# A change to a kernel

A Trainium2 kernel in raw Bass. Each change is traced through the code before it is run; then its result is given, and at the end why.

## The inputs

From the reference program:

~~~python
D_MODEL = 1024
BATCH = 1
SEQ = 1024
DEPTH = 1
MEM_LEN = 256
CONV_CH = D_MODEL // 4
CONV_K = 3
DIFF_HEADS = 4
DIFF_QK_DIM = D_MODEL // 16
DIFF_V_DIM = 2 * DIFF_QK_DIM
MEM_HEADS = 4
MEM_HEAD_DIM = D_MODEL // 16
DIFF_QK_TOTAL = DIFF_HEADS * 2 * DIFF_QK_DIM
DIFF_V_TOTAL = DIFF_HEADS * DIFF_V_DIM
MEM_TOTAL = MEM_HEADS * MEM_HEAD_DIM
IN_WIDTH = 3 * CONV_CH + 2 * DIFF_QK_TOTAL + DIFF_V_TOTAL + MEM_TOTAL
MIX_WIDTH = CONV_CH + DIFF_V_TOTAL + MEM_TOTAL
IN_SPLITS = (CONV_CH, 2 * CONV_CH, 3 * CONV_CH,
             3 * CONV_CH + DIFF_QK_TOTAL,
             3 * CONV_CH + 2 * DIFF_QK_TOTAL,
             3 * CONV_CH + 2 * DIFF_QK_TOTAL + DIFF_V_TOTAL)
N_BUCKETS = 32
MAX_DISTANCE = 128
Q_BLOCK = 128
N_EXPERTS = 32
TOP_K = 4
D_EXPERT = D_MODEL
SWIGLU_ALPHA = 1.702
SWIGLU_LIMIT = 7.0
EXPERT_BLOCK = 128
EPS = 1e-5
NEG = -1e30
kernel_name = "hymba_conv_diffattn_mem_moe_block"
_drawn_inputs = setup_inputs
def setup_inputs(seed: int = 0) -> dict:
    key = jax.random.key(seed)
    ks = jax.random.split(key, 20)
    f32 = jnp.float32
    L, D = DEPTH, D_MODEL
    nrm = lambda k, shape, s: jax.random.normal(k, shape, f32) * s
    gain = lambda k, shape: 1.0 + 0.01 * jax.random.normal(k, shape, f32)
    return {
        "x": jax.random.normal(ks[0], (BATCH, SEQ, D), f32),
        "mem": jax.random.normal(ks[1], (BATCH, MEM_LEN, D), f32),
        "rel_bias": nrm(ks[2], (N_BUCKETS, DIFF_HEADS), 0.5),
        "attn_norm_g": gain(ks[3], (L, D)),
        "w_mix_in": nrm(ks[4], (L, D, IN_WIDTH), D ** -0.5),
        "conv_w": nrm(ks[5], (L, CONV_K, CONV_CH), CONV_K ** -0.5),
        "lambda_qk": nrm(ks[6], (L, 4, DIFF_QK_DIM), 0.1),
        "diff_subln_g": gain(ks[7], (L, DIFF_V_DIM)),
        "mem_norm_g": gain(ks[8], (L, D)),
        "w_mem_kv": nrm(ks[9], (L, D, 2 * MEM_TOTAL), D ** -0.5),
        "w_mix_out": nrm(ks[10], (L, MIX_WIDTH, D), MIX_WIDTH ** -0.5),
        "ffn_norm_g": gain(ks[11], (L, D)),
        "router_w": nrm(ks[12], (L, D, N_EXPERTS), D ** -0.5),
        "router_b": nrm(ks[13], (L, N_EXPERTS), 0.01),
        "w_gate_up": nrm(ks[14], (L, N_EXPERTS, D, 2 * D_EXPERT), D ** -0.5),
        "b_gate_up": nrm(ks[15], (L, N_EXPERTS, 2 * D_EXPERT), 0.01),
        "w_down": nrm(ks[16], (L, N_EXPERTS, D_EXPERT, D), D_EXPERT ** -0.5),
        "b_down": nrm(ks[17], (L, N_EXPERTS, D), 0.01),
        "final_norm_g": gain(ks[18], (D,)),
    }
def setup_inputs(seed=0):
    import zlib
    import numpy as np
    out = dict(_drawn_inputs(seed))
    spreads = {}
    factors = {'diff_subln_g': 19.639,
     'mem_norm_g': 23.475,
     'b_gate_up': 34.859,
     'b_down': 118.953,
     'final_norm_g': 193.134,
     'ffn_norm_g': 5.739,
     'router_b': 19.197}
    for name, (base, spread) in spreads.items():
        noise = np.random.default_rng([zlib.crc32(name.encode()), seed]).standard_normal(out[name].shape)
        drawn = base * np.exp(spread * noise) if base else spread * noise
        out[name] = __import__('jax').numpy.asarray(drawn.astype(out[name].dtype))
    for name, factor in factors.items():
        out[name] = (out[name] * factor).astype(out[name].dtype)
    return out
~~~

## The kernel

This version passes the check below. Parts that the changes do not touch are left out, as marked.

~~~python
import math
from contextlib import ExitStack
import numpy as np
import concourse.bass as bass
from concourse import mybir
f32 = mybir.dt.float32
f32r = mybir.dt.float32r
bf16 = mybir.dt.bfloat16
i32 = mybir.dt.int32
u32 = mybir.dt.uint32
ALU = mybir.AluOpType
ACT = mybir.ActivationFunctionType
AX = mybir.AxisListType
P = 128
D = 1024
S = 1024
KD = D // P
NT = S // P
HALF = 512
# ... lines 20 to 23 left out
UW = 256
EXPERTS = 32
TOPK = 4
# ... lines 27 to 31 left out
ALPHA = 1.702
LIMIT = 7.0
SCALE = QK ** -0.5
SLOTS = 12
PHASE1_SLOTS = 4
CAP = 256
# ... lines 38 to 40 left out
HI_SLOTS = 4
LEAD = 3
UNITS = (("g", 0, 0), ("g", 0, 1), ("u", 0, 0), ("u", 0, 1), ("g", 1, 0), ("g", 1, 1), ("u", 1, 0), ("u", 1, 1),
         ("d", 0, 0), ("d", 1, 0), ("d", 0, 1), ("d", 1, 1))
SHORT = P // 2
LIST = EXPERTS * S
LIST_PAD = P
ROWS = S + P
# ... lines 49 to 57 left out
def hymba_kernel(nc, a, out):
    ctx = ExitStack()
    with ctx:
        def sb(name, shape, dt=f32):
            return ctx.enter_context(nc.sbuf_tensor(name, shape, dt))
        def sem(name):
            return ctx.enter_context(nc.semaphore(name))
# ... lines 65 to 67 left out
        acc_d = nc.dram_tensor("residual_rows", (ROWS, D), f32, kind="Internal").ap()
        list_d = nc.dram_tensor("expert_lists", (LIST + LIST_PAD, 2), f32, kind="Internal").ap()
        with ExitStack() as early_ctx:
            def early_sb(name, shape):
                return early_ctx.enter_context(nc.sbuf_tensor(name, shape, f32r))
# ... lines 73 to 77 left out
            mem_r = early_sb("mem_there", [P, 3072])
            w_hi_r = early_sb("w_hi", [P, 2, KD * UW])
        ring = sb("weight_ring", [P, SLOTS, KD * UW])
        mixT = sb("mixT_hT", [P, KD, S])
        r_v = sb("region_v", [P, 4096])
        r_bias = sb("region_bias", [P, 4096])
        r_mem = sb("region_mem", [P, 3072])
        work = sb("work", [P, 6144])
        def final_tile(t):
            return ring[:, t // 2, D * (t % 2):D * (t % 2) + D]
        def slot(s):
            return ring[:, s, :].rearrange("p (k c) -> p k c", k=KD)
        def home(u):
            return (u + PHASE1_SLOTS) % SLOTS
        def arrived(u, it):
            before = 4 if home(u) < PHASE1_SLOTS else 0
            return it * 16 + 16 * (before + 1)
# ... lines 95 to 118 left out
        kmT = r_mem[:, 2048:2560].rearrange("p (c t) -> p c t", t=MEM)
        vm = r_mem[:, 2560:3072].rearrange("p (m n) -> p m n", m=2)
        wk = work[:, :].rearrange("p (s n) -> p s n", n=1024)
        xg = work[:, 0:BLOCKS * D].rearrange("p (b n) -> p b n", b=BLOCKS)
# ... lines 123 to 133 stand in the diff
        def w_low_part(u):
            at = home(u)
            if at < PHASE1_SLOTS:
                return w_lo_r[:, at, :]
# ... lines 138 to 141 left out
        ident = sb("ident", [P, P])
# ... lines 143 to 149 left out
        lam_in = r_mem[:, 0:4 * QK]
        lam = sb("lam", [P, 8])
        sub_g = sb("sub_g", [P, VD])
# ... lines 153 to 160 stand in the diff
        eps = sb("eps", [P, 1])
        limits = sb("limits", [P, 2])
        ssq = sb("ssq", [P, 10])
# ... lines 164 to 184 left out
        top_e = sb("top_e", [P, NT, TOPK])
# ... lines 186 to 191 left out
        iota_e = sb("iota_e", [P, EXPERTS])
        iota_ei = sb("iota_ei", [P, EXPERTS], i32)
        place = sb("place", [P, EXPERTS])
        dest_j = sb("dest_j", [P, TOPK, EXPERTS])
        dest_f = sb("dest_f", [P, NT, TOPK])
        dest_i = sb("dest_i", [P, NT, TOPK], i32)
        pay = sb("pay", [P, NT, TOPK, 2])
# ... lines 199 to 204 left out
        table_f = sb("table_f", [64, 3])
        table = sb("table", [3, 64], i32)
# ... lines 207 to 209 left out
        nothing = sb("nothing", [1, 1 + BLOCKS, 16])
        ps = ctx.enter_context(nc.psum_tensor("ps", [P, 8, 512], f32))
        names = (
# ... lines 213 to 215 left out
            "ms_done", "ms_max", "ms_exp", "ms_prob", "ms_turned", "ms_t_act", "ms_t_dve", "ms_av", "ms_out",
            "ds_done", "ds_read", "ds_exp", "ds_diff", "ds_turned", "ds_t_act", "ds_av", "ds_out", "ds_sq", "o_std_made",
            "e_y", "e_oT", "e_high", "e_split", "e_mix", "e_x2", "e_x2_sq", "e_xn", "e_hT", "e_hT_act", "e_hT_dve",
# ... lines 219 to 225 stand in the diff
        s = {n: sem(n) for n in names}
        s_x = [sem(f"x_in{n}") for n in range(10)]
# ... lines 228 to 233 stand in the diff
        s_final = [sem(f"final_in{n}") for n in range(NT)]
        s_fout = sem("final_out")
        s_gf = sem("final_gain_in")
        s_fsq = sem("final_std")
        s_fdone = sem("final_done")
# ... lines 239 to 255 left out
        def group_dest(g):
# ... lines 257 to 269 left out
            to, first = (qT, 3) if u < 5 else (kT, 5)
            return to[:, 2 * (u - first) + x, HALF * half:HALF * half + HALF]
        def group_source(g):
            bank = ps[:, g % 8, :]
# ... lines 274 to 313 left out
        def _(sp):
# ... lines 315 to 349 left out
            sp.dma_start(line_d[:, 0:S], line).then_inc(s["line_out"], 16)
            sp.wait_ge(s["consts_made"], 1)
            sp.dma_start(line_d[:, S:LINE], line_neg[:, :]).then_inc(s["line_out"], 16)
# ... lines 353 to 355 left out
            sp.dma_start(rows_d, bass.AP(line_d.tensor, P - 1, [[LINE, HEADS], [-1, P], [1, S]])).then_inc(s["rows_out"], 16)
# ... lines 357 to 365 left out
            def unit_source(e, u):
                side, c, half = UNITS[u]
                col = HALF * c + (D if side == "u" else 0)
                w = w_dn if side == "d" else w_gu
                return w[:, bass.ds(e, 1), 4 * half:4 * half + 4, col:col + HALF].rearrange("p e k n -> p (e k) n")
# ... lines 371 to 380 stand in the diff
            sp.wait_ge(s["ds_av"], NT * HEADS)
            sp.dma_start(ffn_g, a["ffn_norm_g"][0].partition_broadcast(P)).then_inc(s["gain_in"], 16)
            early = [u for u in range(SLOTS) if home(u) in (4, 5, 6, 7, 8, 9)]
            for i in range(NT + 1):
# ... lines 385 to 393 left out
                if i >= 1:
                    j = i - 1
                    sp.wait_ge(s["e_x2"], 2 * i)
                    sp.dma_start(acc_d[P * j:P * j + P, :], wk[:, j % 2, :]).then_inc(s["x2_out"], 16)
                    sp.wait_ge(s["e_xn"], i)
                    sp.dma_start(h_d[P * j:P * j + P, :], wk[:, 2 + j % 2, :]).then_inc(s[f"xn_out{j % 2}"], 16)
            sp.wait_ge(s["e_mix"], 2 * NT)
            sp.wait_ge(s["e_oT"], NT)
            load_biases()
            for u in range(SLOTS):
# ... lines 404 to 409 stand in the diff
            with sp.Fori(0, MAX_ITEMS // GROUP) as group:
                size_group = sp.value_load(table[2:3, bass.ds(group * GROUP + 2, 1)], min_val=0, max_val=CAP + 1)
                with sp.If(size_group > 0):
                    with sp.Fori(0, GROUP) as place_in:
                        k = group * GROUP + place_in
                        here = sp.value_load(table[2:3, bass.ds(k + 2, 1)], min_val=0, max_val=CAP + 1)
                        with sp.If(here > 0):
                            e = sp.value_load(table[0:1, bass.ds(k + 2, 1)], min_val=0, max_val=EXPERTS - 1)
                            for u in range(SLOTS):
                                sp.wait_ge(s["w_used"], k * 12 + (HI_SLOTS + u + 1))
                                sp.dma_start(unit_slot(u), unit_source(e, u)).then_inc(s_w[home(u)], 16)
            sp.wait_ge(s["all_added"], 1)
            for t in range(NT):
                sp.dma_start(final_tile(t), acc_d[P * t:P * t + P, :]).then_inc(s_final[t], 16)
                if t == 0:
                    sp.dma_start(wk[:, 5, :], a["final_norm_g"].partition_broadcast(P)).then_inc(s_gf, 16)
            for t in range(NT):
                sp.wait_ge(s_fdone, t + 1)
                sp.dma_start(out[0, P * t:P * t + P, :], final_tile(t)).then_inc(s_fout, 16)
            sp.wait_ge(s_fout, 16 * NT)
        @block.gpsimd
        def _(pool):
# ... lines 432 to 465 left out
            for i in range(NT):
# ... lines 467 to 469 left out
                for c in range(TOPK):
                    pool.indirect_dma_start(
                        list_d[:, :], bass.IndirectOffsetOnAxis(ap=dest_i[:, i, c:c + 1], axis=0),
                        pay[:, i, c, :], None).then_inc(s["listed"], 16)
            pool.wait_ge(s["listed"], 16 * NT * TOPK)
            pool.wait_ge(s["xn_out0"], 16 * NT // 2)
# ... lines 476 to 480 left out
            def gather(b, kind="full"):
                rows = rows_of(kind)
                pool.indirect_dma_start(
                    xg[rows, b, :], None, h_d[:, :],
                    bass.IndirectOffsetOnAxis(ap=idx_far.bitcast(i32)[rows, b, 0:1], axis=0)).then_inc(s_gather[b], 16)
            def scatter(b, kind="full"):
                rows = rows_of(kind)
                pool.indirect_dma_start(
                    acc_d[:, :], bass.IndirectOffsetOnAxis(ap=idx_now.bitcast(i32)[rows, b, 0:1], axis=0),
                    y_rows[rows, b, :], None, compute_op=ALU.add).then_inc(s_scatter[b], 16)
            load_list(slice(0, CAP))
            pool.wait_ge(s["idx_in"], 16)
# ... lines 493 to 498 stand in the diff
            pool.wait_ge(s["idx_moved"], 1)
            first = pool.value_load(table[1:2, 2:3], min_val=0, max_val=LIST + LIST_PAD - CAP)
            load_list(bass.ds(first, CAP))
# ... lines 502 to 506 left out
            for b in range(BLOCKS):
                pool.wait_ge(s_gather[b], 32)
# ... lines 509 to 514 stand in the diff
                    with pool.Fori(0, GROUP) as place_in:
                        it = group * GROUP + place_in
                        size_now = pool.value_load(table[2:3, bass.ds(it + 1, 1)], min_val=0, max_val=CAP + 1)
                        size_next = pool.value_load(table[2:3, bass.ds(it + 2, 1)], min_val=0, max_val=CAP + 1)
                        size_far = pool.value_load(table[2:3, bass.ds(it + 3, 1)], min_val=0, max_val=CAP + 1)
                        with pool.If(size_now > 0):
                            with pool.If(size_far > 0):
# ... lines 522 to 527 left out
                                by_second(pool, size_far, lambda kind: gather(1, kind),
                                          lambda: pool.dma_start(nothing[0:1, 0, :], ident[0:1, 0:16]).then_inc(s_gather[1], 16))
# ... lines 530 to 533 left out
                            by_second(pool, size_now, lambda kind: scatter(1, kind),
                                      lambda: pool.dma_start(nothing[0:1, 1, :], ident[0:1, 0:16]).then_inc(s_scatter[1], 16))
# ... lines 536 to 539 left out
                            with pool.If(size_next > 0):
# ... lines 541 to 545 left out
                                with pool.If(size_far > 0):
# ... lines 547 to 551 left out
                                    first = pool.value_load(table[1:2, bass.ds(it + 4, 1)], min_val=0,
# ... lines 553 to 560 left out
        def _(pe):
            def mm(o, l, r, first, last):
                return pe.matmul(o, l, r, start=first, stop=last)
# ... lines 564 to 663 left out
            NU = NT * HEADS
# ... lines 665 to 708 left out
            def mix_quarter(i, q):
# ... lines 710 to 712 left out
                to = ps[:, 2 * (i % 2) + q // 2, UW * (q % 2):UW * (q % 2) + UW]
# ... lines 714 to 720 left out
            for i in range(NT + 1):
# ... lines 722 to 748 left out
                if i < NT:
                    mix_quarter(i, 3).then_inc(s["e_mix"], 1)
                if i >= 1:
# ... lines 752 to 754 left out
                    for b in range(j + 1):
                        last = mm(rank_place, (tri if b == j else ones_b)[:, :], chosen_b[:, b, :], b == 0, b == j)
                    last.then_inc(s["e_rank"], 1)
            pe.wait_ge(s["e_rank_read"], NT)
# ... lines 759 to 766 stand in the diff
                    for k in range(4):
                        last = pe.transpose(ps[:, bank + half, P * k:P * k + P],
                                            xg[:, b, HALF * half + P * k:HALF * half + P * k + P], ident[:, :])
# ... lines 770 to 775 left out
            def use_unit(it, u, kinds):
                side, c, half = UNITS[u]
                high = w_high_part(u).rearrange("p (k n) -> p k n", k=4)
                low = w_low_part(u).rearrange("p (k n) -> p k n", k=4)
                rows = a_split if side == "d" else x_split
# ... lines 781 to 783 left out
                elif u == 0:
                    for b in range(len(kinds)):
                        pe.wait_ge(s_xlow[b], it + 1)
                    pe.wait_ge(s["picked"], it + 1)
                for b, kind in enumerate(kinds):
                    bank = ps[:, out_bank(side, c, b, kinds), :]
                    if half == 0:
# ... lines 791 to 794 left out
                                pe.wait_ge(s["silu_made"] if c == 0 else s["up_read"], it * 2 + 3)
                        else:
# ... lines 797 to 810 stand in the diff
                last.then_inc(s["w_used"], 1)
            def item(it, size_next, kinds):
# ... lines 813 to 833 left out
                    pe.sem_inc(s_xturned[1], 1)
                for u in range(10, SLOTS):
# ... lines 836 to 843 stand in the diff
                size_group = pe.value_load(table[2:3, bass.ds(group * GROUP + 1, 1)], min_val=0, max_val=CAP + 1)
                with pe.If(size_group > 0):
# ... lines 846 to 853 left out
        def _(act):
            def high_part(u):
                act.wait_ge(s_w[u % PHASE1_SLOTS], 16 * (u // PHASE1_SLOTS + 1))
# ... lines 857 to 861 left out
            for t in range(10):
                act.wait_ge(s_x[t], 16)
                act.activation(r_mem[:, 2 * S:2 * S + D], x_tile(t), ACT.Square, accum_out=ssq[:, t:t + 1]).then_inc(s["act_chain"], 1)
# ... lines 865 to 910 left out
            NU = NT * HEADS
# ... lines 912 to 919 left out
            for j in range(NU + 3):
# ... lines 921 to 940 left out
                if NU - 16 <= j < NU:
                    q, part = divmod(j - (NU - 16), 4)
                    cols = slice(HALF * part, HALF * part + HALF)
                    act.wait_ge(s_w[q], 16 * 4)
                    act.activation(w_out_hi(q)[:, cols], ring[:, q, cols], ACT.Copy).then_inc(s["wo_high"], 1)
# ... lines 946 to 949 left out
            def mix_high(i):
                if i >= 2:
                    act.wait_ge(s["e_mix"], 2 * (i - 1))
                high, _ = mix_parts(i)
                act.activation(high[:, 0:2, :], conv_b[:, :, P * i:P * i + P], ACT.Copy)
# ... lines 955 to 960 stand in the diff
                act.wait_ge(s["e_x2"], 2 * j + 2)
                act.activation(wk[:, 4, :], wk[:, j % 2, :], ACT.Square, accum_out=e_ssq[:, j:j + 1]).then_inc(s["act_chain"], 1)
                act.wait_ge(s["act_chain"], 10 + j + 1)
                act.activation(e_std[:, j:j + 1], e_ssq[:, j:j + 1], ACT.Sqrt, scale=1.0 / D, bias=eps[:, :]).then_inc(s["e_x2_sq"], 1)
                if j + 2 < NT:
                    mix_high(j + 2)
                act.wait_ge(s["e_hT"], j + 1)
# ... lines 968 to 973 stand in the diff
                    act.preload_act_table(ACT.Sqrt)
            act.preload_act_table(ACT.Sigmoid)
            act.wait_ge(s["limits_made"], 2)
            def high_unit(it, u):
                act.wait_ge(s_w[home(u)], arrived(u, it))
# ... lines 979 to 985 stand in the diff
                cols = rows_of(kind)
                for half in range(2):
                    ins = act.activation(x_split[:, 4 * half:4 * half + 4, b, 0, cols],
                                         ps[:, bank + half, :].rearrange("p (k t) -> p k t", t=P)[:, :, cols], ACT.Copy)
                ins.then_inc(s_xhigh[b], 1)
            def gate_rest(it, c, kinds):
                if "short" in kinds:
                    b = kinds.index("short")
                    act.wait_ge(s["w_used"], it * 12 + (HI_SLOTS + 4 * c + 2))
                    act.wait_ge(s["a_made"], it * 2 + (c + 1))
                    act.activation(gate_b[0:SHORT, b, :], ps[SHORT:P, out_bank("g", c, b, kinds), :], ACT.Copy).then_inc(s["rest_made"], 1)
            def up_rest(it, c, kinds):
                if "short" in kinds:
                    b = kinds.index("short")
                    act.wait_ge(s["w_used"], it * 12 + (HI_SLOTS + 4 * c + 4))
                    act.wait_ge(s["a_turned"], it * 2 + (c + 1))
                    act.activation(up_b[0:SHORT, b, :], ps[SHORT:P, out_bank("u", c, b, kinds), :], ACT.Copy).then_inc(s["rest_made"], 1)
            def sigmoids(it, c, kinds):
                act.wait_ge(s["w_used"], it * 12 + (HI_SLOTS + 4 * c + 2))
                act.wait_ge(s["a_made"], it * 2 + (c + 1))
                for b, kind in enumerate(kinds):
                    rows = rows_of(kind)
                    if kind == "short":
                        act.wait_ge(s["sum_made"], it * 6 + (2 * c + 1))
                    ins = act.activation(sig_b[rows, b, :], gate_b[rows, b, :] if kind == "short" else ps[:, out_bank("g", c, b, kinds), :],
# ... lines 1011 to 1013 left out
                for b, kind in enumerate(kinds):
                    rows = rows_of(kind)
                    ins = act.activation(sig_b[rows, b, :], sig_b[rows, b, :], ACT.Sigmoid, scale=-ALPHA, bias=limits[rows, 1:2])
                ins.then_inc(s["sig_made"], 1)
            def a_high(it, c, kinds):
                act.wait_ge(s["a_turned"], it * 2 + (c + 2))
                for b, kind in enumerate(kinds):
                    cols = rows_of(kind)
                    ins = act.activation(a_split[:, 4 * c:4 * c + 4, b, 0, cols],
                                         ps[:, turn_bank(c, b), :].rearrange("p (k t) -> p k t", t=P)[:, :, cols], ACT.Copy)
                ins.then_inc(s["a_high"], 1)
            def results(it, c, kinds):
# ... lines 1026 to 1030 left out
                cols = slice(HALF * c, HALF * c + HALF)
                for b, kind in enumerate(kinds):
                    if kind == "full":
                        ins = act.activation(y_rows[:, b, cols], ps[:, out_bank("d", c, b, kinds), :], ACT.Copy, scale=idx_now[:, b, 1:2])
                    else:
                        ins = act.activation(y_rows[0:SHORT, b, cols], ps[SHORT:P, out_bank("d", c, b, kinds), :], ACT.Copy)
                ins.then_inc(s["rest_made"] if "short" in kinds else s["y_made"], 1)
            def item(it, size_next, kinds):
# ... lines 1039 to 1054 left out
                high_unit(it, 10)
                high_unit(it, 11)
                a_high(it, 1, kinds)
# ... lines 1058 to 1064 stand in the diff
                    high_unit(it + 1, 2)
                for c in range(2):
                    results(it, c, kinds)
# ... lines 1068 to 1082 stand in the diff
            by_second(act, size_first, lambda kind: x_high(1, 0, kind, 2), lambda: act.sem_inc(s_xhigh[1], 1))
            with act.Fori(0, MAX_ITEMS // GROUP) as group:
                size_group = act.value_load(table[2:3, bass.ds(group * GROUP + 1, 1)], min_val=0, max_val=CAP + 1)
# ... lines 1086 to 1093 left out
            for t in range(NT):
                act.wait_ge(s_final[t], 16)
                act.activation(wk[:, 4, :], final_tile(t), ACT.Square, accum_out=e_ssq[:, t:t + 1]).then_inc(s["act_chain"], 1)
                act.wait_ge(s["act_chain"], 18 + t + 1)
                act.activation(e_std[:, t:t + 1], e_ssq[:, t:t + 1], ACT.Sqrt, scale=1.0 / D, bias=eps[:, :]).then_inc(s_fsq, 1)
        @block.vector
        def _(dve):
            chain = [0]
            def link(ins):
                chain[0] += 1
                ins.then_inc(s["dve_chain"], 1)
                dve.wait_ge(s["dve_chain"], chain[0])
# ... lines 1106 to 1112 left out
            for t in range(10):
# ... lines 1114 to 1116 left out
                if t in (3, 7):
                    half = t // 4
                    low_part(half)
                    cols = slice(HALF * half, HALF * half + HALF)
# ... lines 1121 to 1187 left out
            NU = NT * HEADS
# ... lines 1189 to 1211 left out
            for j in range(NU + 1):
# ... lines 1213 to 1217 left out
                if NU - 15 <= j <= NU:
                    q, part = divmod(j - (NU - 15), 4)
                    cols = slice(HALF * part, HALF * part + HALF)
# ... lines 1221 to 1227 left out
            def norm_heads(i):
# ... lines 1229 to 1232 left out
                dve.tensor_tensor(ov, ov, sub_g[:, :].unsqueeze(1).broadcast_to((P, HEADS, VD)), ALU.mult).then_inc(s["e_y"], 1)
# ... lines 1234 to 1237 left out
            def mix_low(i):
                dve.wait_ge(s["e_high"], i + 1)
                high, low = mix_parts(i)
                high = high.bitcast(f32)
                dve.tensor_tensor(low[:, 2:6, :], ps[:, 4, :].rearrange("p (h t) -> p h t", h=HEADS), high[:, 2:6, :], ALU.subtract)
                dve.tensor_tensor(low[:, 0:2, :], conv_b[:, :, P * i:P * i + P], high[:, 0:2, :], ALU.subtract)
                dve.tensor_tensor(low[:, 6:8, :], mixT[:, 6:8, P * i:P * i + P], high[:, 6:8, :], ALU.subtract).then_inc(s["e_split"], 1)
            norm_heads(0)
            mix_low(0)
            norm_heads(1)
# ... lines 1248 to 1258 stand in the diff
                dve.tensor_tensor(x_half, ps[:, 2 * (i % 2) + half, :], x_half, ALU.add).then_inc(s["e_x2"], 1)
            def choose(j):
                dve.wait_ge(s["e_log"], j + 1)
                dve.tensor_tensor(logits[:, :], ps[:, 7, 0:EXPERTS], router_b[:, :], ALU.add).then_inc(s["e_log_read"], 1)
# ... lines 1263 to 1268 left out
                for c in range(1, TOPK):
                    to = chosen_b[:, j, :] if c == TOPK - 1 else chosen[:, :]
                    ins = dve.scalar_tensor_tensor(out=to, in0=iota_e[:, :], scalar=top_e[:, j, c:c + 1], in1=chosen[:, :],
# ... lines 1272 to 1274 left out
                    else:
                        ins.then_inc(s["e_chosen"], 1)
# ... lines 1277 to 1279 left out
            def destinations(j):
                ranks_read(j)
                link(dve.scalar_tensor_tensor(out=place[:, :], in0=iota_e[:, :], scalar=float(S), in1=place[:, :], op0=ALU.mult, op1=ALU.add))
                for c in range(TOPK):
                    ins = dve.scalar_tensor_tensor(out=dest_j[:, c, :], in0=iota_e[:, :], scalar=top_e[:, j, c:c + 1], in1=place[:, :],
                                                   op0=ALU.is_equal, op1=ALU.mult)
# ... lines 1286 to 1291 stand in the diff
                    add_mixed(j, 1)
                if i >= 2:
                    destinations(j - 1)
                if i >= 1:
# ... lines 1296 to 1302 left out
                    dve.wait_ge(s["e_x2"], 2 * j + 2)
                    dve.scalar_tensor_tensor(out=wk[:, 2 + j % 2, :], in0=wk[:, j % 2, :], scalar=e_rstd[:, j:j + 1], in1=ffn_g,
                                             op0=ALU.mult, op1=ALU.mult).then_inc(s["e_xn"], 1)
# ... lines 1306 to 1312 left out
                if i >= 1:
                    dve.wait_ge(s["e_hT"], j + 1)
# ... lines 1315 to 1323 stand in the diff
            link(dve.tensor_copy(cnt, e0))
            link(dve.tensor_scalar(nch, cnt, float(CAP), 1.0, ALU.is_gt, ALU.add))
            for n in range(2, S // CAP):
# ... lines 1327 to 1345 left out
            link(dve.tensor_tensor(table_f[:, 0:1], t1[:, 0:1], t1[:, 5:6], ALU.mult))
            link(dve.scalar_tensor_tensor(out=t1[:, 6:7], in0=t1[:, 0:1], scalar=float(S), in1=t1[:, 6:7], op0=ALU.mult, op1=ALU.add))
            link(dve.tensor_tensor(table_f[:, 1:2], t1[:, 6:7], t1[:, 5:6], ALU.mult))
# ... lines 1349 to 1355 stand in the diff
                dve.tensor_tensor(w_low_part(u), ring[:, home(u), :], w_high_part(u).bitcast(f32), ALU.subtract)\
                    .then_inc(s["w_low_made"], 1)
            def low_place(part, kind):
                return part[:, :, 1, :] if kind == "full" else part[:, :, 0, SHORT:P]
            def x_low(b, it, kind, bank=6):
                dve.wait_ge(s_xhigh[b], it + 1)
                cols = rows_of(kind)
                for half in range(2):
                    ks = slice(4 * half, 4 * half + 4)
                    ins = dve.tensor_tensor(low_place(x_split[:, ks, b], kind),
                                            ps[:, bank + half, :].rearrange("p (k t) -> p k t", t=P)[:, :, cols],
                                            x_split[:, ks, b, 0, cols].bitcast(f32), ALU.subtract)
                ins.then_inc(s_xlow[b], 1)
            def a_low(it, c, kinds):
                dve.wait_ge(s["a_high"], it * 2 + (c + 1))
                ks = slice(4 * c, 4 * c + 4)
                for b, kind in enumerate(kinds):
                    cols = rows_of(kind)
                    ins = dve.tensor_tensor(low_place(a_split[:, ks, b], kind),
# ... lines 1375 to 1384 left out
            def products(it, c, kinds):
                dve.wait_ge(s["sig_made"], it * 2 + (c + 1))
                for b, kind in enumerate(kinds):
                    rows = rows_of(kind)
                    ins = dve.scalar_tensor_tensor(out=sig_b[rows, b, :], scalar=LIMIT, in1=sig_b[rows, b, :], op0=ALU.min, op1=ALU.mult,
# ... lines 1390 to 1396 left out
                for b, kind in enumerate(kinds):
# ... lines 1398 to 1400 left out
                    ins = dve.tensor_scalar(place, ps[:, out_bank("u", c, b, kinds), :] if kind == "full" else place, LIMIT, -LIMIT,
# ... lines 1402 to 1405 left out
                for b, kind in enumerate(kinds):
                    rows = rows_of(kind)
                    ins = dve.scalar_tensor_tensor(out=up_b[rows, b, :], in0=up_b[rows, b, :], scalar=1.0, in1=sig_b[rows, b, :],
# ... lines 1409 to 1417 left out
            def item(it, size_next, kinds):
# ... lines 1419 to 1444 left out
                if "short" not in kinds:
                    dve.sem_inc(s["sum_made"], 6)
# ... lines 1447 to 1461 stand in the diff
                    with dve.Fori(0, GROUP) as place_in:
                        it = group * GROUP + place_in
                        size_now = dve.value_load(table[2:3, bass.ds(it + 1, 1)], min_val=0, max_val=CAP + 1)
# ... lines 1465 to 1469 left out
            for t in range(NT):
                dve.wait_ge(s_fsq, t + 1)
                link(dve.reciprocal(e_rstd[:, t:t + 1], e_std[:, t:t + 1]))
                dve.scalar_tensor_tensor(out=final_tile(t), in0=final_tile(t), scalar=e_rstd[:, t:t + 1], in1=wk[:, 5, :],
                                         op0=ALU.mult, op1=ALU.mult).then_inc(s_fdone, 1)
# ... lines 1475 to 1491 left out
~~~

## The check

Each version is built for the chip and then run in the instruction-level simulator with its race detector on. The run must end, and the outputs must be finite and agree with the reference within bounds. A version can fail by a data race, a semaphore race, a deadlock, NaN or inf, wrong values, a read of memory that it has not written, or a refusal by the build. The simulator fills memory that was never written with NaN and refuses most reads of bytes that still belong to an earlier tile.

## Change 1, to the kernel above

~~~diff
--- before.py
+++ after.py
@@ -123,11 +123,12 @@
         y_rows = work[:, 2048:2048 + BLOCKS * D].rearrange("p (b n) -> p b n", b=BLOCKS)
         gate_b = work[:, 4096:5120].rearrange("p (b n) -> p b n", b=BLOCKS)
         up_b = work[:, 5120:6144].rearrange("p (b n) -> p b n", b=BLOCKS)
-        bias_at = ((0, 2 * D), (2 * EXPERTS, D))
-        bias_again = r_bias[:, D:3 * D]
-        def bias_part(region, at, part, n=1):
-            row, cols = bias_at[at]
-            return region[row + part * EXPERTS:row + (part + n) * EXPERTS, 0:cols]
+        first_rows, rest_rows, third_rows, last_rows = (slice(n * EXPERTS, n * EXPERTS + EXPERTS) for n in range(4))
+        side_cols, down_cols = slice(0, 2 * D), slice(2 * D, 3 * D)
+        side_again, down_again = r_bias[rest_rows, D:3 * D], r_bias[rest_rows, 0:D]
+        gatesT = w_hi_r[:, 1, 0:S]
+        def bias_pair(t):
+            return (2, 4, 0)[t % 3]
         sig_b = r_mem[:, 2048:3072].rearrange("p (b n) -> p b n", b=BLOCKS)
         def w_high_part(u):
             return hT_hi[:, 2 * (u % HI_SLOTS):2 * (u % HI_SLOTS) + 2, :].rearrange("p k t -> p (k t)")
@@ -153,8 +154,9 @@
         rel = sb("rel", [BUCKETS, HEADS])
         router_w = sb("router_w", [P, KD, EXPERTS])
         router_b = sb("router_b", [P, EXPERTS])
-        pick = ctx.enter_context(nc.sbuf_tensor("pick", [P, 2, EXPERTS], f32r))
-        picked = ctx.enter_context(nc.sbuf_tensor("picked", [P, 2, P + SHORT], f32r))
+        pick = ctx.enter_context(nc.sbuf_tensor("pick", [P, EXPERTS], f32r))
+        picked = ctx.enter_context(nc.sbuf_tensor("picked", [P, P + SHORT], f32r))
+        gates_all = sb("gates_all", [P, NT, EXPERTS])
         line = wk[0:HEADS, 5, :]
         line_neg = sb("line_neg", [HEADS, P])
         one_hot = r_mem[0:BUCKETS, S:2 * S]
@@ -219,7 +221,8 @@
             "e_log", "e_log_read", "e_chosen", "e_exp", "e_rank", "e_rank_read", "e_dest", "x2_out", "xn_out0",
             "listed", "lam_exp", "pool_waited", "xn_out1", "tab_f", "tab_ps", "tab_made",
             "gain_in", "idx_in", "idx_moved", "idx_kept", "all_added", "pick_made",
-            "bias_in", "bias_high", "bias_low", "picked",
+            "bias_in", "bias_blank", "bias_high", "bias_low", "picked",
+            "gates_made", "gates_turned", "gates_high", "gates_low", "down_made", "down_read",
             "w_high_made", "w_low_made", "limits_made", "below_made", "rest_made", "sum_made", "w_used", "up_read", "sig_made", "silu_made", "a_made",
             "a_turned", "a_high", "a_low", "y_made", "pe_item", "act_item", "dve_item",
         )
@@ -228,6 +231,7 @@
         s_w = [sem(f"w_in{n}") for n in range(SLOTS)]
         s_gather = [sem(f"gathered{b}") for b in range(BLOCKS)]
         s_scatter = [sem(f"scattered{b}") for b in range(BLOCKS)]
+        s_down = [sem(f"down_added{n}") for n in range(NT // 2)]
         s_xturned = [sem(f"x_turned{b}") for b in range(BLOCKS)]
         s_xhigh = [sem(f"x_high{b}") for b in range(BLOCKS)]
         s_xlow = [sem(f"x_low{b}") for b in range(BLOCKS)]
@@ -371,10 +375,10 @@
             def unit_slot(u):
                 return ring[:, home(u), :].rearrange("p (k n) -> p k n", k=4)
             def load_biases():
-                for at, name in enumerate(("b_gate_up", "b_down")):
-                    sp.dma_start(bias_part(r_mem, at, 0), a[name][0]).then_inc(s["bias_in"], 16)
-                    sp.dma_start(bias_part(r_mem, at, 1), a[name][0]).then_inc(s["bias_in"], 16)
-                    sp.dma_start(bias_part(bias_again, at, 1), a[name][0]).then_inc(s["bias_in"], 16)
+                for to in (r_mem[first_rows, down_cols], r_mem[rest_rows, down_cols], r_mem[third_rows, down_cols], down_again):
+                    sp.dma_start(to, a["b_down"][0]).then_inc(s["bias_in"], 16)
+                for to in (r_mem[first_rows, side_cols], r_mem[rest_rows, side_cols], side_again):
+                    sp.dma_start(to, a["b_gate_up"][0]).then_inc(s["bias_in"], 16)
             def load_first(u):
                 sp.dma_start(unit_slot(u), unit_source(0, u)).then_inc(s_w[home(u)], 16)
             sp.wait_ge(s["ds_diff"], NT * HEADS)
@@ -404,6 +408,8 @@
                 if u == 8:
                     for b in range(BLOCKS):
                         sp.wait_ge(s_gather[b], 16)
+                if u >= 8:
+                    sp.wait_ge(s_down[home(u)], 32)
                 if u not in early:
                     load_first(u)
             sp.wait_ge(s["tab_made"], 1)
@@ -493,6 +499,11 @@
             for b in range(BLOCKS):
                 gather(b)
             pool.tensor_copy(idx_now[:, :, :], idx_far[:, :, :]).then_inc(s["idx_moved"], 1)
+            for t in range(NT):
+                pool.wait_ge(s["down_read"], t + 1)
+                pool.indirect_dma_start(
+                    acc_d[:, :], bass.IndirectOffsetOnAxis(ap=pay.bitcast(i32)[:, t, 0, 0:1], axis=0),
+                    final_tile(t), None, compute_op=ALU.add).then_inc(s_down[t // 2], 16)
             pool.wait_ge(s["tab_made"], 1)
             for b in range(BLOCKS):
                 pool.wait_ge(s_gather[b], 16)
@@ -509,6 +520,8 @@
             pool.wait_ge(s["idx_kept"], 1)
             first = pool.value_load(table[1:2, 3:4], min_val=0, max_val=LIST + LIST_PAD - CAP)
             load_list(bass.ds(first, CAP))
+            for n in range(NT // 2):
+                pool.wait_ge(s_down[n], 32)
             with pool.Fori(0, MAX_ITEMS // GROUP) as group:
                 size_group = pool.value_load(table[2:3, bass.ds(group * GROUP + 1, 1)], min_val=0, max_val=CAP + 1)
                 with pool.If(size_group > 0):
@@ -759,8 +772,24 @@
             for b in range(NT):
                 last = mm(rank_place, ones_b[:, :], chosen_b[:, b, :], b == 0, b == NT - 1)
             last.then_inc(s["e_rank"], 1)
-            pe.wait_ge(s["tab_f"], 1)
-            pe.transpose(ps[0:3, 4, 0:64], table_f[:, :], ident[0:64, 0:64]).then_inc(s["tab_ps"], 1)
+            pe.wait_ge(s["e_x2"], 2 * NT)
+            pe.wait_ge(s["gates_made"], NT)
+            for t in range(NT):
+                last = pe.transpose(ps[first_rows, t // 4, P * (t % 4):P * (t % 4) + P], gates_all[:, t, :], ident[:, :])
+            last.then_inc(s["gates_turned"], 1)
+            pe.wait_ge(s["gates_high"], 2)
+            pe.wait_ge(s["gates_low"], 1)
+            pe.wait_ge(s["bias_low"], 1)
+            for t in range(NT):
+                if t >= 3:
+                    pe.wait_ge(s["down_read"], t - 2)
+                for c in range(2):
+                    last = mm(ps[:, bias_pair(t) + c, :], gatesT[:, P * t:P * t + P], mem_r[:, 2 * D + HALF * c:2 * D + HALF * c + HALF],
+                              True, True)
+                last.then_inc(s["down_made"], 1)
+                if t == 5:
+                    pe.wait_ge(s["tab_f"], 1)
+                    pe.transpose(ps[0:3, 6, 0:64], table_f[:, :], ident[0:64, 0:64]).then_inc(s["tab_ps"], 1)
             pe.wait_ge(s["tab_made"], 1)
             def turn_x(b, bank=6):
                 for half in range(2):
@@ -797,14 +826,14 @@
                             pe.wait_ge(s["silu_made"] if side == "g" else s["up_read"], it * 2 + (c + 1 if len(kinds) > 1 else 1))
                             if (len(kinds), b, c) in ((2, 1, 0), (1, 0, 1)):
                                 pe.wait_ge(s["y_made"], it * 2 + 1)
-                        which = 1 if side == "d" else 0
-                        row = picked[:, which, 0:P] if kind == "full" else picked[:, which, SHORT:SHORT + P]
-                        at = (D if side == "u" else 0) + HALF * c
-                        mm(bank, row, mem_r[:, at:at + HALF], True, False)
+                        if side != "d":
+                            row = picked[:, 0:P] if kind == "full" else picked[:, SHORT:SHORT + P]
+                            at = (D if side == "u" else 0) + HALF * c
+                            mm(bank, row, mem_r[:, at:at + HALF], True, False)
                     for kk in range(4):
                         k = 4 * half + kk
                         first, second = rows[:, k, b, 0, :], rows[:, k, b, 1, :]
-                        mm(bank, first, high[:, kk, :], False, False)
+                        mm(bank, first, high[:, kk, :], side == "d" and k == 0, False)
                         last = mm(bank, first, low[:, kk, :], False, kind == "short" and k == KD - 1)
                         if kind == "full":
                             last = mm(bank, second, high[:, kk, :], False, k == KD - 1)
@@ -836,8 +865,11 @@
                     use_unit(it, u, kinds)
             for b in range(BLOCKS):
                 pe.wait_ge(s_gather[b], 16)
+                if b == 1:
+                    pe.wait_ge(s["down_read"], 7)
                 turn_x(b, 6 - 4 * b)
             pe.wait_ge(s["bias_low"], 2)
+            pe.wait_ge(s["down_read"], NT)
             pe.sem_inc(s["w_used"], HI_SLOTS)
             pe.sem_inc(s["a_turned"], 1)
             with pe.Fori(0, MAX_ITEMS // GROUP) as group:
@@ -955,6 +987,9 @@
                 act.activation(high[:, 6:8, :], mixT[:, 6:8, P * i:P * i + P], ACT.Copy)
                 act.wait_ge(s["e_oT"], i + 1)
                 act.activation(high[:, 2:6, :], ps[:, 4, :].rearrange("p (h t) -> p h t", h=HEADS), ACT.Copy).then_inc(s["e_high"], 1)
+            def first_high(u):
+                act.wait_ge(s_w[home(u)], arrived(u, 0))
+                act.activation(w_high_part(u), ring[:, home(u), :], ACT.Copy).then_inc(s["w_high_made"], 1)
             for i in range(2):
                 mix_high(i)
             for j in range(NT):
@@ -968,6 +1003,10 @@
                 if j >= 1:
                     act.wait_ge(s["e_log"], j)
                 act.activation(h2T[:, 0:4, :], ps[:, 5, :].rearrange("p (k t) -> p k t", t=P), ACT.Copy).then_inc(s["e_hT_act"], 1)
+                if j == NT - 1:
+                    act.wait_ge(s["e_mix"], 2 * NT)
+                    for u in range(2):
+                        first_high(u)
                 act.wait_ge(s["e_chosen"], j + 1)
                 act.activation(top_exp[:, :], top8[:, 0:TOPK], ACT.Exp, bias=top_neg[:, :], accum_out=top_sum[:, :]).then_inc(s["e_exp"], 1)
                 if j + 1 < NT:
@@ -979,7 +1018,7 @@
                 act.wait_ge(s["w_used"], it * 12 + (u + 1))
                 act.activation(w_high_part(u), ring[:, home(u), :], ACT.Copy).then_inc(s["w_high_made"], 1)
             def pick_expert(e):
-                act.activation(picked[:, :, 0:P], pick[:, :, e].bitcast(f32).broadcast_to((P, 2, P)), ACT.Copy)\
+                act.activation(picked[:, 0:P], pick[:, e].bitcast(f32).broadcast_to((P, P)), ACT.Copy)\
                     .then_inc(s["picked"], 1)
             def x_high(b, it, kind, bank=6):
                 act.wait_ge(s_xturned[b], it + 1)
@@ -1058,7 +1097,7 @@
                 with act.If(size_next > 0):
                     high_unit(it + 1, 0)
                     expert = act.value_load(table[0:1, bass.ds(it + 2, 1)], min_val=0, max_val=EXPERTS - 1)
-                    act.wait_ge(s["w_used"], it * 12 + (HI_SLOTS + 10))
+                    act.wait_ge(s["w_used"], it * 12 + (HI_SLOTS + 7))
                     pick_expert(bass.ds(expert, 1))
                     by_second(act, size_next, lambda kind: x_high(1, it + 1, kind), lambda: act.sem_inc(s_xhigh[1], 1))
                     high_unit(it + 1, 1)
@@ -1068,15 +1107,21 @@
                 if "short" not in kinds:
                     act.sem_inc(s["rest_made"], 6)
             act.sem_inc(s["y_made"], 1)
-            act.wait_ge(s["e_mix"], 2 * NT)
-            for u in range(LEAD):
-                act.wait_ge(s_w[home(u)], arrived(u, 0))
-                act.activation(w_high_part(u), ring[:, home(u), :], ACT.Copy).then_inc(s["w_high_made"], 1)
-            act.wait_ge(s["bias_in"], 16 * 6)
-            for at in range(2):
-                act.activation(bias_part(mem_r, at, 0, 2), bias_part(r_mem, at, 0, 2), ACT.Copy).then_inc(s["bias_high"], 1)
+            first_high(2)
+            act.wait_ge(s["xn_out0"], 16 * NT // 2)
+            act.wait_ge(s["gates_turned"], 1)
+            for rows in (first_rows, rest_rows):
+                act.activation(gatesT[rows, :].rearrange("p (a n) -> p a n", a=2), ps[first_rows, 0:2, :], ACT.Copy).then_inc(s["gates_high"], 1)
+            act.wait_ge(s["bias_in"], 16 * 7)
+            act.wait_ge(s["bias_blank"], 2)
+            for cols in (down_cols, side_cols):
+                act.activation(mem_r[:, cols], r_mem[:, cols], ACT.Copy).then_inc(s["bias_high"], 1)
             act.wait_ge(s["pick_made"], 1)
             pick_expert(slice(0, 1))
+            for t in range(NT):
+                act.wait_ge(s["down_made"], t + 1)
+                act.activation(final_tile(t).rearrange("p (a n) -> p a n", a=2), ps[:, bias_pair(t):bias_pair(t) + 2, :], ACT.Copy)\
+                    .then_inc(s["down_read"], 1)
             x_high(0, 0, "full")
             act.wait_ge(s["tab_made"], 1)
             size_first = act.value_load(table[2:3, 1:2], min_val=0, max_val=CAP + 1)
@@ -1248,11 +1293,8 @@
             mix_low(1)
             norm_heads(2)
             dve.wait_ge(s["consts_made"], 1)
-            dve.memset(picked[:, :, P:P + SHORT].bitcast(f32), 0.0)
-            for which in range(2):
-                at = 2 * EXPERTS * which
-                ins = dve.tensor_tensor(pick[:, which, :], ident[:, at:at + EXPERTS], ident[:, at + EXPERTS:at + 2 * EXPERTS], ALU.add)
-            ins.then_inc(s["pick_made"], 1)
+            dve.memset(picked[:, P:P + SHORT].bitcast(f32), 0.0)
+            dve.tensor_tensor(pick[:, :], ident[:, 0:EXPERTS], ident[:, EXPERTS:2 * EXPERTS], ALU.add).then_inc(s["pick_made"], 1)
             def add_mixed(i, half):
                 dve.wait_ge(s["e_mix"], 2 * i + half + 1)
                 x_half = wk[:, i % 2, HALF * half:HALF * half + HALF]
@@ -1286,6 +1328,13 @@
                 link(ins)
                 link(dve.reduce_sum(dest_f[:, j, :], dest_j[:, :, :], axis=AX.X))
                 dve.tensor_copy(dest_i[:, j, :], dest_f[:, j, :]).then_inc(s["e_dest"], 1)
+            def gate_rows(j):
+                for c in range(TOPK):
+                    ins = dve.tensor_scalar(dest_j[:, c, :], iota_e[:, :], top_e[:, j, c:c + 1], pay[:, j, c, 1:2], ALU.is_equal, ALU.mult)
+                link(ins)
+                ins = dve.reduce_sum(gates_all[:, j, :], dest_j[:, :, :].rearrange("p c e -> p e c"), axis=AX.X)
+                ins.then_inc(s["gates_made"], 1)
+                dve.wait_ge(s["gates_made"], j + 1)
             for i in range(NT + 1):
                 j = i - 1
                 if i >= 1:
@@ -1315,9 +1364,22 @@
                     if j >= 1:
                         dve.wait_ge(s["e_log"], j)
                     dve.tensor_copy(h2T[:, 4:8, :], ps[:, 6, :].rearrange("p (k t) -> p k t", t=P)).then_inc(s["e_hT_dve"], 1)
+                    if j == NT - 1:
+                        dve.wait_ge(s["e_mix"], 2 * NT)
+                        dve.memset(r_mem[last_rows, down_cols], 0.0).then_inc(s["bias_blank"], 1)
+                        dve.memset(r_mem[2 * EXPERTS:P, side_cols], 0.0).then_inc(s["bias_blank"], 1)
                     choose(j)
+                    if j < NT - 1:
+                        gate_rows(j)
             destinations(NT - 1)
             ranks_read(NT)
+            gate_rows(NT - 1)
+            dve.wait_ge(s["gates_high"], 1)
+            dve.tensor_tensor(gatesT[third_rows, :].rearrange("p (a n) -> p a n", a=2), ps[first_rows, 0:2, :],
+                              gatesT[first_rows, :].bitcast(f32).rearrange("p (a n) -> p a n", a=2), ALU.subtract).then_inc(s["gates_low"], 1)
+            dve.wait_ge(s["bias_high"], 1)
+            dve.tensor_tensor(mem_r[rest_rows, down_cols], down_again, mem_r[rest_rows, down_cols].bitcast(f32), ALU.subtract)\
+                .then_inc(s["bias_low"], 1)
             cnt, nch, end, start, tmp, oh = (t32[:, n, :] for n in range(6))
             e0 = place[0:64, :]
             jj = iota_p[0:64, :]
@@ -1349,7 +1411,7 @@
             dve.scalar_tensor_tensor(out=table_f[:, 2:3], in0=t1[:, 4:5], scalar=1.0, in1=t1[:, 5:6], op0=ALU.add, op1=ALU.mult)\
                 .then_inc(s["tab_f"], 1)
             dve.wait_ge(s["tab_ps"], 1)
-            dve.tensor_copy(table[:, :], ps[0:3, 4, 0:64]).then_inc(s["tab_made"], 1)
+            dve.tensor_copy(table[:, :], ps[0:3, 6, 0:64]).then_inc(s["tab_made"], 1)
             dve.wait_ge(s["tab_made"], 1)
             def low_unit(it, u):
                 dve.wait_ge(s["w_high_made"], it * 12 + (u + 1))
@@ -1447,15 +1509,15 @@
                 dve.sem_inc(s["dve_item"], 1)
             for name in ("silu_made", "up_read", "a_made"):
                 dve.sem_inc(s[name], 1)
-            for u in range(LEAD):
-                low_unit(0, u)
-            for at in range(2):
-                dve.wait_ge(s["bias_high"], at + 1)
-                dve.tensor_tensor(bias_part(mem_r, at, 1), bias_part(bias_again, at, 1), bias_part(mem_r, at, 1).bitcast(f32),
-                                  ALU.subtract).then_inc(s["bias_low"], 1)
+            low_unit(0, 0)
+            dve.wait_ge(s["bias_high"], 2)
+            dve.tensor_tensor(mem_r[rest_rows, side_cols], side_again, mem_r[rest_rows, side_cols].bitcast(f32), ALU.subtract)\
+                .then_inc(s["bias_low"], 1)
             x_low(0, 0, "full")
             size_first = dve.value_load(table[2:3, 1:2], min_val=0, max_val=CAP + 1)
             by_second(dve, size_first, lambda kind: x_low(1, 0, kind, 2), lambda: dve.sem_inc(s_xlow[1], 1))
+            low_unit(0, 1)
+            low_unit(0, 2)
             with dve.Fori(0, MAX_ITEMS // GROUP) as group:
                 size_group = dve.value_load(table[2:3, bass.ds(group * GROUP + 1, 1)], min_val=0, max_val=CAP + 1)
                 with dve.If(size_group > 0):
~~~

### Trace

1. Hunks in order.
- Views: `bias_part` becomes row and column slices. New: `gatesT = w_hi_r[:, 1, 0:S]` and `bias_pair(t)` = banks 2, 4, 0.
- `pick` and `picked` lose a dimension; `gates_all` is new.
- Semaphores: gates_*, down_*, bias_blank, and four `s_down`.
- SP: seven bias loads; units 8 to 11 wait `s_down`.
- Pool: eight scatter-adds from `final_tile(t)`, then waits before the item loop.
- PE: gate transposes (banks 0, 1) and eight bias matmul pairs; the table moves to bank 6. Down units drop the bias matmul and start at k == 0. `turn_x(1)` and the loop wait `down_read`.
- ACT: `first_high`, gate and bias copies, bias tiles to the ring; the `pick_expert` wait drops to 7.
- DVE: `gate_rows`, memsets, `gates_low`, `bias_low`; low units reordered.

2. Bias algebra. Down columns hold high bias in rows 0-31, low in 32-63, high in 64-95 and zero in 96-127. `gatesT` holds gate high, high, low. The products are gh·bh + gh·bl + gl·bh. Rows 96-127 of `gatesT` are not written here; are they NaN? The `xn_out0` wait suggests that `gatesT` lies over `wk[:, 2, :]`, whose xn rows are finite. Times the zero from `memset(r_mem[last_rows, down_cols], 0.0)` they add nothing. The allocation lines are partly left out, so the overlay is inferred.

3. Side bias. `pick[:, e]` is one at rows e and e+32. Rows 64-127 of `r_mem[:, side_cols]` are zeroed by the second memset before `bias_blank` reaches 2. Short kinds read `picked[:, 64:192]`, whose tail is memset to zero. The bias enters once.

4. Unit order: index 6 is ("u", 1, 0), the last reader of `picked`. Its completion brings `w_used` to 4 + 7 within the item, so `HI_SLOTS + 7` is exact. Down units start with `side == "d" and k == 0`, the first matmul into the bank. That covers all 128 output rows, since `first` has 128 columns for both kinds.

5. Bias matmul banks. t=0 uses 2,3; t=1 uses 4,5; t=2 uses 0,1; t=3 returns to 2,3 after `down_read` 1. Tile 7 uses 4,5 after `down_read` 5, which covers t=4. Tile 2 overwrites gate banks 0,1 after `gates_high` 2 and `gates_low` 1. `turn_x(1)` uses 2,3 after `down_read` 7, which covers t=6. The table goes to bank 6 at t=5 and `turn_x(0)` waits `tab_made`. The earlier mix tiles in banks 0-3 were read by `e_x2` 16. PE write reuse is ordered.

6. Bias tiles in the ring. `final_tile(t)` is slot t//2, the home of units 8-11. ACT writes it after `down_made`, Pool reads it after `down_read`, and SP reloads it after `s_down[home] >= 32`, two completions of 16. Each tile adds 128 distinct rows if `pay[..., 0]` carries the token number; its writer is left out. The earlier x2 stores to `acc_d` read wk[0:2], which the gathers overwrite, so a wait on them is to be expected before the gathers; that line is left out. Item scatters follow all four `s_down` waits.

7. Could it hang? The SP biases precede the unit 8 wait. ACT needs `gates_turned`, for which PE needs `gates_made` 8; DVE gives that after `ranks_read(NT)`, without needing ACT's later copies. `tab_f` at t=5 depends on DVE work after `bias_low` 1, which ACT's `bias_high` 1 releases. ACT then drains tiles; `down_read` 8 frees Pool, then SP. No cycle shows. ACT's `first_high(0)` needs slot 4, an early load; its exact placement is left out.

8. Gate rows. `dest_j` is written four times, linked, reduced, and waited through `gates_made`, so `destinations` may reuse it. `pay[:, j, c, 1:2]` is a pointer scalar read directly after `choose(j)`. Is its writer linked? The Trainium skill (VectorE) warns that an unsemaphored same-engine read-after-write can be stale. The lines that write the weights are left out, so this stays open.

9. ACT and DVE on the gate banks. ACT loops `for rows in (first_rows, rest_rows)`, and both copies read `ps[first_rows, 0:2, :]`, each incrementing `gates_high`. DVE does `dve.wait_ge(s["gates_high"], 1)` and then reads `ps[first_rows, 0:2, :]`. Copy one raises the count to 1 and releases DVE; copy two starts on ACT at the same time. Both stream banks 0 and 1 in partitions 0-31, 1024 elements each. Does anything order ACT's second copy against DVE's subtract?
- DVE waits on 1, not 2, and ACT waits on nothing from DVE there. The only joint wait is on PE, after both.
- Could DVE be late? Before its wait stand only `gate_rows(NT-1)`, which PE already needed for the transposes, so DVE is already waiting.
- The Trainium skill's PSUM page says that ScalarE and VectorE on one bank and quadrant collide, two reads included, and that readers then mostly get wrong data.
- Contrast `x_low` and `a_low`: they wait for the whole ACT pass over their bank.

This is an unordered bank conflict on practically every schedule, if the detector counts read against read.

10. Remaining operands. The DVE gate subtract has one PSUM and one SBUF input, which is legal; both SBUF inputs of the bias subtracts start at partition 32. Output at partition 64 from input at 0 is a plain quadrant start. `r_mem` down columns were free of attention data by `e_mix` 16; whether `h2T` lies there is left out.

11. Weighing. Algebra, PE bank reuse, ring reuse and waits hold on the printed lines. The one visible defect is the `gates_high` wait of 1, which lets DVE read banks 0 and 1 beside ACT's second copy. The unlinked-`pay` question is a lesser possibility of the same class. The forecast is a PSUM bank conflict, with real doubt whether two reads are reported; if they are not, a pass is likely.

Verdict before the run: it fails with a data race (chance of passing: 47 in 100).

### Result

The version failed with a data race.

~~~text
PsumBankConflict: PSUM bank conflict (core 0): DVE READ(ps) and the earlier Activation READ(ps) both use PSUM bank 0, partitions 0-31, and nothing orders them: the earlier instruction is Activation instruction #352 and engine DVE is only synchronized with Activation instructions through #351.
Prior Instruction I-6015 : ACT Activation out=[dt.float32r@w_hi_set+133120:[[4096, 32], [1, 1024]]] in=[dt.float32@ps_set:[[4096, 32], [1, 1024]], 0, 1, 0] func=ActivationFunctionType.Copy  update:S[gates_high]++1
Current Instruction I-7963 : DVE TensorTensor wait:S[gates_high]>=1 out=[dt.float32r@w_hi_set+264192:[[4096, 32], [1, 1024]]] in=[dt.float32@ps_set:[[4096, 32], [1, 1024]], dt.float32@w_hi_set+2048:[[4096, 32], [1, 1024]]] op=AluOpType.subtract  update:S[gates_low]++1
~~~

## Trying a fix

Step 9 found this fault. The message pairs DVE's subtract, released at gates_high>=1, with Activation instruction #352, ACT's second copy; DVE is synchronized only through #351. Both read bank 0, partitions 0-31. The wait must count both copies; every other printed wait on gates_high already does.

~~~diff
--- before.py
+++ after.py
@@ -1375,5 +1375,5 @@
             ranks_read(NT)
             gate_rows(NT - 1)
-            dve.wait_ge(s["gates_high"], 1)
+            dve.wait_ge(s["gates_high"], 2)
             dve.tensor_tensor(gatesT[third_rows, :].rearrange("p (a n) -> p a n", a=2), ps[first_rows, 0:2, :],
                               gatesT[first_rows, :].bitcast(f32).rearrange("p (a n) -> p a n", a=2), ALU.subtract).then_inc(s["gates_low"], 1)
~~~

With a count of 2 the subtract starts after both ACT copies, and neither copy waits for DVE's later work, so no cycle arises. PE already asks for 2. The gate rows had run clean before this message, which weakens the doubt about pay. What remains unseen is later: the reuse of r_bias columns 0 to D, the scatter-adds against the stores to acc_d, and the item loop. The printed waits cover these where they can be checked. Chance of passing: 81 in 100.

The patched version read memory that it had not written, or went out of bounds.

~~~text
RuntimeError: Attempt to read data for sbuf tensor w_hi (id: 12) accessed memory that's potentially conflicting with
  - work (line 62, 
~~~

### A second try, on top of the first

The bank conflict no longer shows; the first patch let the run reach another fault that it had hidden. The message is cut: it names a read of w_hi on bytes that conflict with work. `gatesT` is `w_hi_r[:, 1, 0:S]`. ACT writes its rows 0-31 and 32-63, DVE rows 64-95, three quarters in all. The added matmul takes `gatesT[:, P * t:P * t + P]`, all 128 rows, so rows 96-127 are read without a write through `gatesT`. They likely still belong to work. The zeros in `r_mem[last_rows, down_cols]` cancel values but do not make those bytes written. A repair has to write rows 96-127 through `gatesT` after the `xn_out0` wait. A third ACT copy does that with finite gates, and both waits on `gates_high` then become 3.

~~~diff
--- before.py
+++ after.py
@@ -778,5 +778,5 @@
                 last = pe.transpose(ps[first_rows, t // 4, P * (t % 4):P * (t % 4) + P], gates_all[:, t, :], ident[:, :])
             last.then_inc(s["gates_turned"], 1)
-            pe.wait_ge(s["gates_high"], 2)
+            pe.wait_ge(s["gates_high"], 3)
             pe.wait_ge(s["gates_low"], 1)
             pe.wait_ge(s["bias_low"], 1)
@@ -1111,5 +1111,5 @@
             act.wait_ge(s["xn_out0"], 16 * NT // 2)
             act.wait_ge(s["gates_turned"], 1)
-            for rows in (first_rows, rest_rows):
+            for rows in (first_rows, rest_rows, last_rows):
                 act.activation(gatesT[rows, :].rearrange("p (a n) -> p a n", a=2), ps[first_rows, 0:2, :], ACT.Copy).then_inc(s["gates_high"], 1)
             act.wait_ge(s["bias_in"], 16 * 7)
@@ -1375,5 +1375,5 @@
             ranks_read(NT)
             gate_rows(NT - 1)
-            dve.wait_ge(s["gates_high"], 2)
+            dve.wait_ge(s["gates_high"], 3)
             dve.tensor_tensor(gatesT[third_rows, :].rearrange("p (a n) -> p a n", a=2), ps[first_rows, 0:2, :],
                               gatesT[first_rows, :].bitcast(f32).rearrange("p (a n) -> p a n", a=2), ALU.subtract).then_inc(s["gates_low"], 1)
~~~

All four row groups of `gatesT` are now written before PE reads them, and the fourth meets zero bias rows, so the sums stay the same. The three ACT copies wait for nothing that follows them, and both waiters count 3, so neither a cycle nor the bank conflict returns. The cut message leaves some doubt about the exact read. The scatter-adds and the item loop have not yet been shown to run. Chance of passing: 77 in 100.

The patched version passed the check.

The run confirms both repairs together; the first did not pass alone, the third copy was not tried without a raised wait, and the patched version was not run on a chip. It cures the bank conflict: `gates_high` 3 stands behind all three ACT copies of the gates out of banks 0 and 1. "A repair has to write rows 96-127" is too strict: a matmul over rows 0-95 of both operands would leave them unread. The cut message names `w_hi` and work but no rows; that rows 96-127 are meant was inferred from the printed writes, and the run with the third copy bears it out. DVE's subtract now waits for a third copy, as it must in this version, since that copy reads the same banks and quadrant.

## Why change 1 failed

The deciding rule is on the Trainium skill's PSUM page: two engines on one bank and 32-partition quadrant need an order, two reads included. The page measured ScalarE read against VectorE read raising `PSUM_COLLISION`, with mostly wrong data for the readers, so a chip is harmed when the two overlap, which is likely here (not run). Before the change there were no gate copies, so no such pair existed.

The second fault has another rule: the simulator refuses most reads of bytes that still belong to another tensor, a matmul operand's too, whatever factor they meet. A zero in `r_mem[last_rows, down_cols]` settles the product, not the read. If the rows held finite values, as step 2 inferred, a chip would have added nothing there, and for this second fault the third copy only quiets the check. Before the change no `gatesT` existed.

The trace in hindsight. The forecast of a bank conflict was right, and step 9 decided it. The result settles its doubt about read against read: the detector counts them. Step 2 fell short. It closed rows 96-127 of `gatesT` by the value of the product, through an inferred overlay with `wk`, and did not ask whether the check would let those bytes be read as `w_hi`. The run of the first try met that second fault; the patched version writes the rows with a third ACT copy. Step 11 was therefore wrong to call the `gates_high` wait the one visible defect, and its view that a pass was likely if two reads were not reported was too hopeful. Steps 6, 7, 8 and 10 rest partly on left-out lines. Step 8's `pay` read stands unchanged in the patched version, which the checker accepted.

To carry over. When one engine reads a PSUM bank in several instructions and another waits on their shared counter, check that each of those reads is ordered before or after the other engine's access to that bank and quadrant, by this count or by another wait. An order with the producer of its SBUF input alone is not enough, since on trn2 two overlapping reads by different engines also collide. For the simulator, check too that every row a matmul contracts over was last written through that tensor, even where the other operand is zero.
